# A change to a kernel

A Trainium2 kernel in Tile. Each change is traced through the code before it is run; then its result is given, and at the end why.

## The inputs

From the reference program:

~~~python
D_MODEL = 1024
BATCH = 1
SEQ = 1024
DEPTH = 2
DEC_BATCH = 8
DEC_SEQ = 8
PAST_LEN = 8192
PAGE_SIZE = 128
N_MIXERS = 2
N_A = (DEPTH + 1) // 2
N_B = DEPTH // 2
CONV_A = 3
CONV_B = 31
D_FF = ((8 * D_MODEL // 3 + 255) // 256) * 256
PLE_DIM = 256
RMS_EPS = 1e-6
LN_EPS = 1e-5
kernel_name = "hybrid_shortconv_conformer_decoder_step"
_first_inputs = setup_inputs
_narrow_inputs = setup_inputs
_drawn_inputs = setup_inputs
def setup_inputs(seed: int = 0) -> dict:
    key = jax.random.key(seed)
    ks = iter(jax.random.split(key, 40))
    f32 = jnp.float32
    D = D_MODEL
    def nrm(shape, scale):
        return jax.random.normal(next(ks), shape, f32) * scale
    def gain(shape):
        return 1.0 + nrm(shape, 0.01)
    return {
        "x_prompt": nrm((BATCH, SEQ, D), 1.0),
        "x_sample": nrm((DEC_BATCH, DEC_SEQ, D), 1.0),
        "p_prompt": nrm((DEPTH, BATCH, SEQ, PLE_DIM), 1.0),
        "p_sample": nrm((DEPTH, DEC_BATCH, DEC_SEQ, PLE_DIM), 1.0),
        "state_conv_a": nrm((N_A, DEC_BATCH, CONV_A - 1, D), 1.0),
        "state_conv_b": nrm((N_B, DEC_BATCH, CONV_B - 1, D), 0.5),
        "g_mix": gain((DEPTH, D)),
        "g_ffn": gain((DEPTH, D)),
        "g_ple": gain((DEPTH, D)),
        "g_final": gain((D,)),
        "a_w_in": nrm((N_A, D, 3 * D), D ** -0.5),
        "a_conv": nrm((N_A, CONV_A, D), CONV_A ** -0.5),
        "a_w_out": nrm((N_A, D, D), D ** -0.5),
        "b_w_pw1": nrm((N_B, D, 2 * D), D ** -0.5),
        "b_b_pw1": nrm((N_B, 2 * D), 0.01),
        "b_conv": nrm((N_B, CONV_B, D), CONV_B ** -0.5),
        "b_b_conv": nrm((N_B, D), 0.01),
        "b_ln_g": gain((N_B, D)),
        "b_ln_b": nrm((N_B, D), 0.01),
        "b_w_pw2": nrm((N_B, D, D), D ** -0.5),
        "b_b_pw2": nrm((N_B, D), 0.01),
        "ffn_w_gu": nrm((DEPTH, D, 2 * D_FF), D ** -0.5),
        "ffn_w_down": nrm((DEPTH, D_FF, D), D_FF ** -0.5),
        "ple_w_gate": nrm((DEPTH, D, D), D ** -0.5),
        "ple_w_proj": nrm((DEPTH, PLE_DIM, D), PLE_DIM ** -0.5),
    }
def setup_inputs(seed=0):
    import zlib
    import numpy as np
    out = dict(_first_inputs(seed))
    spreads = {}
    factors = {}
    for name, (base, spread) in spreads.items():
        noise = np.random.default_rng([zlib.crc32(name.encode()), seed]).standard_normal(out[name].shape)
        drawn = base * np.exp(spread * noise) if base else spread * noise
        out[name] = __import__('jax').numpy.asarray(drawn.astype(out[name].dtype))
    for name, factor in factors.items():
        out[name] = (out[name] * factor).astype(out[name].dtype)
    return out
def setup_inputs(seed=0):
    out = dict(_narrow_inputs(seed))
    wider = {'g_mix': 3.67,
     'g_ffn': 8.83,
     'g_ple': 12.0,
     'g_final': 6.4,
     'b_b_pw1': 5.84,
     'b_b_conv': 8.81,
     'b_ln_g': 12.0,
     'b_ln_b': 12.0,
     'b_b_pw2': 11.21}
    for name, times in wider.items():
        mean = out[name].mean()
        out[name] = (mean + times * (out[name] - mean)).astype(out[name].dtype)
    return out
def setup_inputs(seed=0):
    import zlib
    import numpy as np
    out = dict(_drawn_inputs(seed))
    spreads = {}
    factors = {'g_ple': 2.738}
    for name, (base, spread) in spreads.items():
        noise = np.random.default_rng([zlib.crc32(name.encode()), seed]).standard_normal(out[name].shape)
        drawn = base * np.exp(spread * noise) if base else spread * noise
        out[name] = __import__('jax').numpy.asarray(drawn.astype(out[name].dtype))
    for name, factor in factors.items():
        out[name] = (out[name] * factor).astype(out[name].dtype)
    return out
~~~

## The kernel

This version passes the check below. Parts that the changes do not touch are left out, as marked.

~~~python
from collections import deque
from contextlib import ExitStack
import math
import numpy as np
import concourse.bacc as bacc
import concourse.bass as bass
import concourse.tile as tile
from concourse import mybir
from concourse._compat import with_exitstack
from concourse.bass_utils import run_bass_kernel_spmd
F32 = mybir.dt.float32
F32R = mybir.dt.float32r
# ... lines 13 to 15 left out
P = 128
D = 1024
KD = D // P
# ... lines 19 to 22 left out
SEQ = 1024
NS = 8
LS = 8
T = SEQ + NS * LS
CA = 3
CB = 31
HALF = 512
TB = T - HALF
RMS_EPS = 1e-6
LN_EPS = 1e-5
POOL_TAPS = 7
# ... lines 34 to 36 left out
for _name, _n in (
    ("g_mix", 2 * KD), ("g_ffn", 2 * KD), ("g_ple", 2 * KD), ("g_final", KD),
# ... lines 39 to 44 left out
LA = CA - 1
LB = CB - 1
UA0_COLS = LA + SEQ + NS * (LA + LS)
SMP_A = LA + SEQ
UA_COLS = LB + HALF
UB_COLS = LB + HALF + NS * (LB + LS)
SMP_B = LB + HALF
# ... lines 52 to 57 stand in the diff
WH = KH * P
N_MIX = 4 * KD
N_UNITS_0 = N_MIX + 3 * KF
N_PLE = KD + KP
N_PW1 = 2 * KD
N_UNITS_1 = KD + 3 * KF + KD
N_UNITS = N_UNITS_0 + N_PLE + N_PW1 + KP + N_UNITS_1
class Group:
    def __init__(self, off, n, chunks, base, width):
        self.off, self.n, self.chunks, self.base, self.width = off, n, chunks, base, width
GJ = Group(0, T, [(0, 288), (288, 512), (800, 288)], 224, 1536)
GA = Group(0, HALF, [(0, HALF)], 0, 512)
GB = Group(HALF, TB, [(0, TB // 2), (TB // 2, TB // 2)], HALF - TB // 2, 1024)
GS = Group(0, T, [(0, TH // 2), (TH // 2, TH // 2)], HALF - TH // 2, 1024)
GB1 = Group(HALF, 320, [(0, 320)], 0, 512)
GB2 = Group(HALF + 320, TB - 320, [(0, TB - 320)], 0, 512)
def hidden_order(split):
    starts = np.cumsum([0] + split).tolist()
    ops = [("up", i) for i in range(split[0])]
    for b, n in enumerate(split):
        nxt = range(starts[b + 1], starts[b + 2]) if b + 1 < len(split) else range(0)
        if len(nxt):
            ops.append(("up", nxt[0]))
        ops.append(("down", b, starts[b], n))
        ops += [("up", i) for i in nxt[1:]]
# ... lines 83 to 92 left out
        self.engine, self.fixed, self.column, self.at = engine, fixed, column, 0.0
# ... lines 94 to 101 left out
        self.at = max(self.at, other.at)
# ... lines 103 to 109 left out
class Net:
    RAW, RING = 2, 3
    FIRST = slice(0, 2 * P), slice(2 * P, KD * P)
    def __init__(self, ctx, tc, xT, wall, pT, sa, sb, vecs, yT, sa_p, sa_s, sb_p, sb_s):
# ... lines 114 to 119 left out
        rest = list(range(N_UNITS - N_UNITS_1, N_UNITS))
        pw1 = middle[-N_PW1:]
        self.order = first + middle + middle[:-N_PW1] + proj[:1] + pw1 + proj[1:] + 2 * rest + rest[-KD:]
        self.raw, self.hi, self.lo = {}, {}, {}
# ... lines 124 to 126 left out
        self.pairs, self.cell = {}, {}
        self.to_stage = deque((u, i) for u in dict.fromkeys(self.order[len(first):]) for i in range(2))
        self.staged, self.staging, self.stage_raw = {}, None, deque()
        self.stage_slots, self.stage_at, self.stage_ends = None, 0.0, False
        self.bg = deque()
        self.spare = []
        self.slots = deque(["w"] * self.RING)
        self.shift_late = True
        self.sums_split = True
        self.lanes = [deque(), deque()]
        self.lane_cost = [0.0, HALF_TILE]
        self.pe_later = []
    def wtile(self, name, slot, dtype=F32):
        return self.pw.tile([P, KD * P], dtype, name=name, tag=f"w{slot}", bufs=1)
# ... lines 141 to 162 left out
    def prep_first(self, piece):
        nc = self.nc
        for u in range(2):
            if piece == 0:
                self.hi[u], self.lo[u] = self.wpair()
            c = self.FIRST[piece]
            nc.scalar.activation(self.hi[u][:, c], self.raw[u][:, c], AF.Copy)
            (nc.gpsimd if piece else nc.vector).tensor_tensor(
                self.lo[u][:, c], self.raw[u][:, c], self.hi[u][:, c].bitcast(F32), ALU.subtract)
        self.n_prep = 2
    def prep_to(self, n):
        nc = self.nc
        while self.n_prep < min(n, self.limit):
            u = self.n_prep
            self.fetch_to(u + 1)
            raw = self.raw.pop(u)
            kind = self.slots[0]
            self.slots.rotate(-1)
            if kind == "w":
                hi, lo = self.wpair()
            else:
                hi, lo = (
# ... lines 185 to 187 left out
            nc.scalar.activation(hi, raw, AF.Copy)
            if self.order[u] in self.staged:
                nc.sync.dma_start(lo.bitcast(F32), self.staged[self.order[u]])
            else:
                nc.gpsimd.wait(nc.scalar)
                nc.gpsimd.tensor_tensor(lo, raw, hi.bitcast(F32), ALU.subtract)
            self.hi[u], self.lo[u] = hi, lo
            self.n_prep += 1
            self.fetch_to(u + 1 + self.RAW + len(self.spare))
            self.hi.pop(u - len(self.slots), None)
            self.lo.pop(u - len(self.slots), None)
    def stage(self, flush=False):
        nc = self.nc
        if self.stage_slots is None or not flush and nc.tensor.at < self.stage_at:
            return
        self.stage_at = max(self.stage_at + self.STAGE_EVERY, nc.tensor.at - self.STAGE_EVERY / 2)
# ... lines 204 to 206 left out
        if done is not None:
            (u, i), lo = done
            if u not in self.staged:
                self.staged[u] = self.pd.tile([P, KD * P], F32, name=f"dlo{u}")
            nc.scalar.dma_start(self.staged[u][:, i * WH:(i + 1) * WH], lo)
        fetch = self.to_stage and not self.stage_ends
        if self.stage_raw and (len(self.stage_raw) == len(raws) - 2 or not fetch):
# ... lines 214 to 216 left out
            nc.scalar.activation(hi, raw, AF.Copy)
            nc.gpsimd.wait(nc.scalar)
            nc.gpsimd.tensor_tensor(raw.bitcast(F32R), raw, hi.bitcast(F32), ALU.subtract)
            self.staging = u, raw
        if fetch:
# ... lines 222 to 225 left out
            self.stage_raw.append(((u, i), raw))
    def stage_with(self, his=None, raws=None):
# ... lines 228 to 230 left out
        self.stage_slots, self.stage_at = his and (deque(his), deque(raws)), self.nc.tensor.at
        self.stage_ends = False
    def stage_tiles(self, pool, a, b):
        return [lambda name, dtype, i=i: pool.tile([P, WH], dtype, name=name, tag=f"s{i}", bufs=1) for i in range(a, b)]
    ORDER = "A11", "S2", "S3", "S1", "S4", "A12", "A22"
    ORDER_0 = "A11", "A12", "S2", "S3", "S1", "S4", "A22"
    def pair_fetch(self, i):
        raw = [self.wtile("wraw", k) for k in range(2)]
        self.pairs[i] = {
            n: t[:, c * WH:(c + 1) * WH] for t, n, c in zip(
                (raw[0], raw[0], raw[1], raw[1]), ("A11", "A12", "A21", "A22"), (0, 1, 0, 1))}
        for k, t in enumerate(raw):
            self.nc.sync.dma_start(t, self.wall[N_MIX + 2 * i + k])
    def pair_sums(self, i):
        nc = self.nc
        p = self.pairs[i]
        s = self.pws.tile([P, 4, WH], F32, name="ws", tag="s", bufs=1)
        for k in range(4):
            p[f"S{k + 1}"] = s[:, k]
        for d, a, b, op in ("S1", "A21", "A22", ALU.add), ("S2", "S1", "A11", ALU.subtract), (
                "S4", "A12", "S2", ALU.subtract), ("S3", "A11", "A21", ALU.subtract):
            nc.vector.tensor_tensor(p[d], p[a], p[b], op)
    def pair_cell(self, i, name):
        nc = self.nc
        pool, tag = self.ring[0]
        self.ring.rotate(-1)
        w = pool.tile([P, 2, WH], F32R, name="w7", tag=tag, bufs=1)
        src = self.pairs[i][name]
        nc.scalar.activation(w[:, 0], src, AF.Copy)
# ... lines 260 to 267 stand in the diff
                        ps[:, GS.base + c:GS.base + c + n], w[:, h, k * P:(k + 1) * P], x[:, part, c:c + n],
                        start=(k == 0 and i == 0), stop=(k == len(xs) - 1 and i == 2),
                    )
            self.stage()
    def block(self, g, ps, blk, x, first, last):
        u, s = divmod(blk, KD)
        whi = self.hi[u][:, s * P:(s + 1) * P]
        wlo = self.lo[u][:, s * P:(s + 1) * P]
        for i, (w, part) in enumerate(((whi, 0), (whi, 1), (wlo, 0))):
            for c, n in g.chunks:
                self.nc.tensor.matmul(
                    ps[:, g.base + c:g.base + c + n], w,
                    x[part][:, c:c + n] if isinstance(x, tuple) else x[:, part, c:c + n],
                    start=(first and i == 0), stop=(last and i == 2),
                )
    def psum(self, g):
        return self.pps.tile([P, max(g.width, self.PSW)], F32, name="ps", tag="ps")
    def item(self, g, rhs, mid=()):
        ps = self.psum(g)
        for k, x in enumerate(rhs):
            self.prep_to(self.blk // KD + len(self.slots))
            self.block(g, ps, self.blk, x, k == 0, k == len(rhs) - 1)
            self.blk += 1
            self.stage()
            for at, f in mid:
                if at == k:
                    f()
        self.nc.vector.wait(self.nc.tensor)
        return ps[:, g.base:g.base + g.n]
    def pair(self, g, rhs):
        ps = [self.psum(g) for _ in range(2)]
        self.prep_to(self.blk // KD + len(self.slots))
        for k, x in enumerate(rhs):
# ... lines 301 to 303 left out
        return [p[:, g.base:g.base + g.n] for p in ps]
# ... lines 305 to 313 left out
        live = [i for i in range(2) if self.lanes[i]]
# ... lines 315 to 324 left out
    def after(self, ahead=None):
        self.later()
        nc = self.nc
        while ahead is not None and max(
                nc.vector.at - ahead, nc.gpsimd.at - ahead - self.POOL_AHEAD) < nc.tensor.at:
            step = self.next_bg()
            if step is None:
                break
            step[1]()
    def drain(self):
        while True:
            step = self.next_bg()
            if step is not None:
                step[1]()
            elif self.pe_later:
# ... lines 340 to 342 left out
    def vec(self, name, j, n=1):
        c = _V[name] + j * n
        return self.v[:, c:c + n]
    def split(self, dst, src, scale=None):
        nc = self.nc
        nc.scalar.activation(dst[:, 0], src, AF.Copy, scale=1.0 if scale is None else scale)
        if scale is None:
            nc.vector.tensor_tensor(dst[:, 1], src, dst[:, 0].bitcast(F32), ALU.subtract)
        else:
            nc.vector.scalar_tensor_tensor(
                dst[:, 1], src, scale, dst[:, 0].bitcast(F32), ALU.mult, ALU.subtract)
    def tmp(self, g, name="t"):
        return self.pt.tile([P, self.TW], F32, name=name, tag="t")[:, :g.n]
    def hs(self, g, j):
        return self.h[j][:, g.off:g.off + g.n]
    def norm_split(self, g, j, gain, by_pool=False):
        if self.pYA is not None and g is GA:
            y = self.pYA.tile([P, 2, HALF], F32R, name="hna", tag="YA")
        else:
            y = self.pY.tile([P, 2, self.YW], F32R, name="hn", tag="Y")[:, :, :g.n]
        if by_pool:
            t = self.tmp(g, "hg")
            self.nc.scalar.activation(y[:, 0], self.hs(g, j), AF.Copy, scale=gain)
            self.nc.scalar.activation(t, self.hs(g, j), AF.Copy, scale=gain)
            self.nc.gpsimd.tensor_tensor(y[:, 1], t, y[:, 0].bitcast(F32), ALU.subtract)
# ... lines 368 to 381 stand in the diff
        if not self.sums_split:
            return [src]
        hi, lo = (
            self.pt.tile([P, self.TW], F32R, name=n, tag="t")[:, :g.n] for n in ("sh", "sl"))
        self.nc.scalar.activation(hi, src, AF.Copy)
        self.nc.vector.tensor_tensor(lo, src, hi.bitcast(F32), ALU.subtract)
        return hi, lo
    def ones_mm(self, ps, parts, c):
        for i, x in enumerate(parts):
            w = self.ones if len(parts) == 1 else self.ones_r
            self.nc.tensor.matmul(ps, w, x[:, c], start=(i == 0), stop=(i == len(parts) - 1))
    def rsqrt(self, v, out, g):
        nc = self.nc
        e = self.tmp(g, "nt")
# ... lines 396 to 398 left out
        nc.vector.scalar_tensor_tensor(out, e, 1.5, out, ALU.add, ALU.mult)
    def sum_p(self, g, parts, use):
        for i, (c, n) in enumerate(g.chunks):
            if not self.PSW:
                ps = self.pps.tile([P, 512], F32, name="st", tag=f"m{i % 2}", bufs=1)[:, :n]
            else:
                ps = self.pps.tile([P, self.PSW], F32, name="ps", tag="ps")[:, :n]
            self.ones_mm(ps, parts, slice(c, c + n))
            use(ps, slice(c, c + n))
    def rms(self, g, begin, end):
# ... lines 409 to 411 left out
        def two():
            v = self.sqacc if g is GJ else self.tmp(g, "nv")
            self.sum_p(g, self.parts, lambda ps, c: nc.vector.tensor_scalar(
                v[:, c], ps, 1.0 / D, RMS_EPS, ALU.mult, ALU.add))
            self.rsqrt(v, self.rg(g), g)
        return (begin, one), (end, two)
    def rg(self, g):
        return self.r[:, g.off:g.off + g.n]
    def add_h(self, g, j, ps, bias=None):
        h = self.hs(g, j)
        if bias is None:
            self.nc.vector.tensor_tensor(h, ps, h, ALU.add)
        else:
            self.nc.vector.scalar_tensor_tensor(h, ps, bias, h, ALU.add, ALU.add)
    def mixer_a(self, y):
        nc = self.nc
        g = GJ
        r = self.rg(g)
        self.r2 = self.pu0.tile([P, T], F32, name="r2", bufs=1)
        acts = {}
        def up(f):
            u = self.pu0.tile([P, UA0_COLS], F32, name="u0", tag="u0")
# ... lines 434 to 446 stand in the diff
                psb = self.item(g, y, self.rms(g, 1, 4))
                b = self.tmp(g)
                nc.scalar.activation(b, psb, AF.Copy)
                psb = b
                nc.vector.tensor_tensor(self.r2, r, r, ALU.mult)
            for o, i in ((u[:, LA:LA + SEQ], self.r2[:, :SEQ]), (usm[:, :, LA:], smp(self.r2[:, SEQ:]))):
                nc.gpsimd.tensor_tensor(o, o, i, ALU.mult)
            nc.sync.dma_start(self.sa_p[f], u[:, SEQ:SEQ + LA])
            nc.sync.dma_start(smp(self.sa_s[f]), usm[:, :, LS:])
            w = self.vec("a_conv", f, CA)
            q = self.tmp(g)
            for k in reversed(range(CA)):
                for o, i in ((q[:, :SEQ], u[:, k:k + SEQ]), (smp(q[:, SEQ:]), usm[:, :, k:k + LS])):
                    if k == CA - 1:
                        nc.scalar.activation(o, i, AF.Copy, scale=w[:, k:k + 1])
                    else:
                        nc.vector.scalar_tensor_tensor(o, i, w[:, k:k + 1], o, ALU.mult, ALU.add)
            nc.gpsimd.tensor_tensor(q, q, r, ALU.mult)
            if f:
                psb = self.item(g, y)
            nc.vector.tensor_tensor(q, psb, q, ALU.mult)
            a = self.pX.tile([P, 2, T], F32R, name="act", tag="X")
            self.split(a, q)
            acts[f] = a
        self.hidden(g, MIX_SPLIT, up, acts, js=MIX_J, last=self.mixer_end)
    def mixer_end(self, i, ps):
# ... lines 473 to 517 stand in the diff
            if op[0] == "up":
                up(op[1])
                continue
            _, b, k0, n = op
            for i, j in enumerate(js):
                ps = self.item(g, [acts[k0 + i] for i in range(n)])
                if last and b == len(split) - 1:
                    last(i, ps)
                    continue
                self.add_h(g, j, ps)
                if b == len(split) - 1:
                    out.append(self.norm_split(g, j, self.vec(gain, layer * KD + j)))
                    self.norm_stat(g, j)
                self.after(bg)
        return out
    def ffn0_up(self, early):
        nc = self.nc
        g, lo, up = GJ, slice(0, TH), slice(TH, T)
        r = self.rg(g)
        self.parts = [self.pt.tile([P, T], F32R, name=n, tag="t") for n in ("sh", "sl")]
        def halves():
            nc.scalar.activation(self.parts[0], self.sqacc, AF.Copy)
            nc.vector.tensor_tensor(self.parts[1], self.sqacc, self.parts[0].bitcast(F32), ALU.subtract)
        (_, _), (_, factors) = self.rms(g, 0, 0)
        for f in range(KF):
# ... lines 543 to 546 left out
            t, s = self.tmp(g), self.tmp(g, "s")
            def go(a, b):
                ps = self.psum(GS)
                self.product(ps, self.cell.pop((f, a)), [self.right[b, k] for k in range(KH)])
                return ps[:, GS.base:GS.base + TH]
            def add(d, a, b):
                nc.vector.tensor_tensor(d, a, b, ALU.add)
            def next_weights(m):
# ... lines 555 to 571 stand in the diff
                halves()
            next_weights(1)
            add(s[:, lo], go("S3", "T3"), t[:, up])
            next_weights(2)
            q = go("S1", "T1")
            if f == 0:
                factors()
            add(t[:, up], q, t[:, up])
            add(s[:, up], q, s[:, lo])
# ... lines 581 to 583 left out
            add(t[:, up], go("S4", "B22"), t[:, up])
            next_weights(4)
            if f:
                add(t[:, lo], go("A12", "B21"), t[:, lo])
# ... lines 588 to 590 left out
            nc.vector.tensor_tensor(s[:, up], s[:, up], r[:, up], ALU.mult)
            add(s[:, lo], go("A22", "T4"), s[:, lo])
            next_weights(6)
            nc.vector.tensor_tensor(s[:, lo], s[:, lo], r[:, lo], ALU.mult)
            nc.vector.tensor_tensor(t, t, s, ALU.mult)
            self.ad[f] = self.pd.tile([P, T], F32, name=f"ad{f}")
            nc.sync.dma_start(self.ad[f], t)
    def act_load(self, queue):
        f = len(self.acts)
        low, high = (pool.tile([P, T], F32R, name="act", tag=tag, bufs=1) for pool, tag in self.places.popleft())
        t = self.tmp(GJ, "ta")
        queue.dma_start(t, self.ad[f])
        self.acts.append((high, low))
        return t
    def act_split(self, f, t):
        high, low = self.acts[f]
        self.nc.scalar.activation(high, t, AF.Copy)
        self.nc.vector.tensor_tensor(low, t, high.bitcast(F32), ALU.subtract)
    def ffn0_down(self, swap):
        nc = self.nc
        g = GJ
        out, at = {GA: [], GB: []}, 0
# ... lines 613 to 620 stand in the diff
                self.add_h(g, j, self.item(g, self.acts[at:at + n]))
                if loads:
                    self.act_split(*loads.pop(0))
                if not last:
                    continue
                if j == 0:
                    swap()
                for q in out:
                    out[q].append(self.norm_split(q, j, self.vec("g_ple", j)))
                self.norm_stat(g, j)
            at += n
        return out[GA], out[GB]
    def ffn(self, g, layer, y, bg=None):
# ... lines 634 to 636 left out
        def up(f):
            t = self.tmp(g)
# ... lines 639 to 643 left out
            psg = self.item(g, y)
            if f == 0:
                psu = self.item(g, y, self.rms(g, *self.RMS_AT[g]))
                gate(psg)
            else:
                gate(psg)
                psu = self.item(g, y)
            nc.vector.tensor_tensor(t, psu, t, ALU.mult)
            a = self.pX.tile([P, 2, self.TW], F32R, name="act", tag="X")[:, :, :g.n]
            nc.scalar.activation(a[:, 0], t, AF.Copy)
            nc.vector.tensor_tensor(a[:, 1], t, a[:, 0].bitcast(F32), ALU.subtract)
            self.after(bg)
            acts[f] = a
        return self.hidden(g, FFN_SPLIT, up, acts, layer, "g_ple", bg)
    def load_p(self, g, layer):
        raw = [self.tmp(g, "praw") for _ in range(KP)]
# ... lines 660 to 662 left out
    def split_p(self, g, raw, pool):
        p = [pool.tile([P, 2, self.TW], F32R, name="p", tag="X")[:, :, :g.n] for _ in range(KP)]
        for k in range(KP):
            self.split(p[k], raw[k])
        return p
    def gate(self, g, ps):
        t = self.tmp(g)
# ... lines 670 to 672 left out
    def ple0(self, g, y, pool, by_pool, mids, bg=None, late=False):
# ... lines 674 to 676 left out
        norm = lambda j: out.append(self.norm_split(g, j, self.vec("g_mix", KD + j), j in by_pool))
        def proj(j, ps):
            nc.vector.tensor_tensor(t[j], ps, t[j], ALU.mult)
            nc.vector.tensor_tensor(self.hs(g, j), self.hs(g, j), t.pop(j), ALU.add)
            if j == KD - 1 and not late:
                norm(j)
            self.norm_stat(g, j)
        held = None
        for op, j in ple_order():
            if op == "gate":
                ps = self.item(g, y, mids.get(j, ()))
# ... lines 688 to 699 left out
            else:
                ps = self.item(g, p)
# ... lines 702 to 707 left out
    def proj1(self, p, items, bg, each=lambda i: None):
        nc = self.nc
        first, tiles = self.blk, sorted({j for j, _ in items})
        for j in tiles:
            self.pp[j] = self.pd.tile([P, T], F32, name=f"pp{j}")
        for i, (j, g) in enumerate(items):
            self.blk = first + KP * (j - tiles[0])
            ps = self.item(g, p[g])
            t = self.tmp(g)
            if g is GA:
                nc.vector.tensor_copy(t, ps)
            else:
                nc.scalar.activation(t, ps, AF.Copy)
# ... lines 721 to 723 left out
    def ple1(self, g, y, mids, bg=None, hold=0, last=False):
        nc = self.nc
        def load(j):
            if g is not GA:
                return self.plb[j][:, g.off - HALF:g.off - HALF + g.n]
            t = self.ppl.tile([P, TB], F32, name="pl", tag="pl", bufs=4)[:, :g.n]
            nc.sync.dma_start(t, self.pp[j][:, g.off:g.off + g.n])
            return t
        def add(j, t):
            nc.vector.tensor_tensor(t, t, pl.pop(j), ALU.mult)
            nc.vector.tensor_tensor(self.hs(g, j), self.hs(g, j), t, ALU.add)
            if not last or j < KD - 1:
                self.norm_stat(g, j)
            else:
                self.last_sq = self.tmp(g, "sq")
                nc.scalar.activation(self.last_sq, self.hs(g, j), AF.Square)
            if last:
                nc.scalar.activation(self.hs(g, j), self.hs(g, j), AF.Copy, scale=self.vec("g_final", j))
        pl = {j: load(j) for j in range(2)}
        held, gated = [], []
# ... lines 744 to 794 left out
    def conv(self, g, j, done=None):
# ... lines 796 to 804 left out
        rest = list(range(1 + POOL_TAPS, CB))
# ... lines 806 to 855 left out
    def ln_stats(self, g, j):
        nc = self.nc
        z = self.z(g, j)
        if j == 0:
            self.s1, self.s2, self.c = (
                self.pc.tile([P, TB], F32, name=n, tag=n, bufs=1)[:, :g.n] for n in ("s1", "s2", "c"))
# ... lines 862 to 864 left out
            def mean():
                self.shift_late = False
                self.sum_p(g, self.zparts, lambda ps, c: nc.scalar.activation(self.c[:, c], ps, AF.Copy, scale=1.0 / P))
                nc.gpsimd.tensor_tensor(z, z, self.c, ALU.subtract)
                nc.scalar.activation(self.s2, z, AF.Square)
                nc.scalar.activation(self.s1, z, AF.Copy)
            self.pe_later += [[1, begin], [2, mean]]
            return
        sq = self.tmp(g, "sq")
        nc.scalar.activation(sq, z, AF.Square)
        nc.gpsimd.tensor_tensor(self.s1, self.s1, z, ALU.add)
        nc.gpsimd.tensor_tensor(self.s2, self.s2, sq, ALU.add)
    def ln_factors(self, g, then):
        nc = self.nc
        mu = self.mu = self.pc.tile([P, TB], F32, name="mu", tag="c", bufs=1)[:, :g.n]
        rs = self.rs = self.pc.tile([P, TB], F32, name="rs", tag="rs", bufs=1)[:, :g.n]
# ... lines 881 to 886 left out
        def two():
            v, e = self.tmp(g, "nv"), self.tmp(g, "nm")
            nc.vector.tensor_tensor(e, mu, mu, ALU.mult)
            self.sum_p(g, self.parts_2, lambda ps, c: nc.vector.scalar_tensor_tensor(
                v[:, c], ps, 1.0 / D, e[:, c], ALU.mult, ALU.subtract))
            nc.vector.tensor_scalar(v, v, LN_EPS, None, ALU.add)
            self.rsqrt(v, rs, g)
            then()
        self.pe_later += [[1, halves_1], [2, one], [2, halves_2], [3, two]]
    def ln_apply(self, g, tiles, out, cost=0.7, by_pool=True):
        nc = self.nc
        def scale(j, pool, tag):
            z = self.z(g, j)
            (nc.gpsimd if by_pool else nc.vector).tensor_tensor(z, z, self.mu, ALU.subtract)
            nc.vector.tensor_tensor(z, z, self.rs, ALU.mult)
        def act(j, pool, tag):
            z = self.z(g, j)
            nc.scalar.activation(
                z, z, AF.Silu, scale=self.vec("b_ln_g", j), bias=self.vec("b_ln_b", j))
            out[j] = pool.tile([P, 2, TB], F32R, name="cact", tag=tag)[:, :, :g.n]
            nc.scalar.activation(out[j][:, 0], z, AF.Copy)
        def low(j, pool, tag):
            nc.vector.tensor_tensor(out[j][:, 1], self.z(g, j), out[j][:, 0].bitcast(F32), ALU.subtract)
        for i in range(len(tiles) + 2):
            for lag, c, f in ((0, cost, scale), (1, 0.1, act), (2, 0.7, low)):
                if 0 <= i - lag < len(tiles):
                    self.bg.append((c, lambda f=f, t=tiles[i - lag]: f(*t)))
    def pw2(self, g, act, bg=None, mid=()):
        x = [act[j] for j in range(KD)]
        y = []
        for j in range(KD):
            self.add_h(g, j, self.item(g, x, mid if j == 1 else ()), self.vec("b_b_pw2", j))
            y.append(self.norm_split(g, j, self.vec("g_ffn", KD + j)))
            self.norm_stat(g, j)
            self.after(bg)
        return y
    def final(self, g, j):
        h = self.hs(g, j)
        self.nc.vector.scalar_tensor_tensor(
            h, h, self.vec("g_final", j), self.rg(g), ALU.mult, ALU.mult)
        self.nc.sync.dma_start(self.yT[j][:, g.off:g.off + g.n], h)
    def finish(self, g):
        nc = self.nc
        v, r = self.tmp(g, "nv"), self.rg(g)
        nc.scalar.activation(v[:, 0:1], self.ones[:, 0:1], AF.Abs_reciprocal_sqrt)
        ps = self.psum(GB)[:, :g.n]
        nc.tensor.matmul(ps, self.ones, self.sqacc[:, g.off:g.off + g.n], start=True, stop=False)
        nc.tensor.matmul(ps, self.ones, self.last_sq, start=False, stop=True)
        nc.vector.tensor_scalar(v, ps, 1.0 / D, RMS_EPS, ALU.mult, ALU.add)
# ... lines 936 to 940 left out
    def run(self):
        nc, tc, ctx = self.nc, self.tc, self.ctx
        def pool(name, c=ctx, side="left", space=None, bufs=1):
            kw = {} if space is None else {"space": space}
            return c.enter_context(tc.tile_pool(name=name, bufs=bufs, side=side, reuse_waits="tile", **kw))
# ... lines 946 to 950 left out
        self.pw = pool("w")
        pst = pool("stat")
        self.r = pst.tile([P, T], F32, name="r")
        self.sqacc = pst.tile([P, T], F32, name="sqacc")
# ... lines 955 to 957 left out
        g0 = slice(_V["g_mix"], _V["g_mix"] + KD)
        nc.sync.dma_start(self.v[:, g0], self.vecs[:, g0])
        for j in range(KD):
            self.h[j] = ph.tile([P, T], F32, name=f"h{j}", tag=f"h{j}")
# ... lines 962 to 968 left out
        c_x, c_y, c_t, c_u, c_ps, c_st, c_y2 = (ExitStack() for _ in range(7))
        self.TW = self.YW = T
        self.PSW = 0
        self.pYA = None
        self.pd = pool("dram", space=bass.MemoryType.DRAM)
        self.pps = pool("ps_j", c_ps, space=PSUM, bufs=2)
        self.pY = pool("y_j", c_y, side="right", bufs=KD)
# ... lines 976 to 982 stand in the diff
        warm = self.pps.tile([P, 512], F32, name="st", tag="m0", bufs=1)[:, :P]
        for _ in range(self.WARM):
            nc.tensor.matmul(warm, self.ones, self.ones, start=True, stop=True)
        y = []
        for j in range(KD):
            y.append(self.norm_split(GJ, j, self.vec("g_mix", j)))
            if j < 2:
# ... lines 990 to 992 left out
            if j >= self.LAG:
                self.norm_stat(GJ, j - self.LAG, nc.vector)
        for j in range(KD - self.LAG, KD):
            self.norm_stat(GJ, j, nc.vector)
        def last_down():
# ... lines 998 to 1001 left out
            py = pool("y_16", c_y, side="right")
            py2 = pool("y_6", c_y2, side="right")
            self.cells = {}
            free = [(py, f"y{i}") for i in range(2 * KD)]
            for k in range(KH - 1):
                for n in ("B11", "T1"):
                    self.cells[n, k] = py2, f"z{len(self.cells)}"
            for k in range(KH - 1):
                for n in ("B21", "T2", "B22", "T3", "T4"):
                    self.cells[n, k] = free.pop(0)
# ... lines 1012 to 1027 stand in the diff
        self.pps = pool("ps_s", c_ps, space=PSUM, bufs=4)
# ... lines 1029 to 1034 stand in the diff
        self.places = deque(places[i % len(places)] for i in range(KF - DOWN_0[-1]))
        self.acts = []
        def early():
            self.n_raw = self.n_prep = N_MIX + 2 * KF
            self.blk = self.n_raw * KD
            self.limit = len(self.order)
            self.n_conv += 2
            self.fetch_to(self.n_raw + self.RAW)
            t = [self.act_load(nc.sync) for _ in range(DOWN_0[0])]
            self.prep_to(self.n_raw - self.RAW + 1)
            for f in range(DOWN_0[0]):
# ... lines 1046 to 1052 stand in the diff
        c_st.close()
        c_x.close()
        c_ps.close()
        c_ps = ExitStack()
        self.pps = pool("ps_d", c_ps, space=PSUM, bufs=2)
        self.PSW = 0
        px = pool("x_d", c_x)
        self.places += [[(px, f"x{2 * i}"), (px, f"x{2 * i + 1}")] for i in range(DOWN_0[-1])]
        at = [
            lambda name, dtype, i=i: py.tile([P, T], dtype, name=name, tag=f"y{i}", bufs=1)[:, :WH]
# ... lines 1063 to 1065 left out
        def swap():
# ... lines 1067 to 1071 left out
            self.pY = pool("y", side="right", bufs=KD)
            self.pYA = pool("y_a", c_ya, side="right", bufs=KD)
        ya, yb = self.ffn0_down(swap)
# ... lines 1075 to 1084 left out
        self.pt = pool("t", bufs=self.T_BUFS)
        self.pps = pool("ps_a0", c_ps, space=PSUM, bufs=6)
        self.PSW = GA.width
        ya = self.ple0(GA, ya, pool("p", c_p, bufs=2), (6,), {
# ... lines 1089 to 1095 left out
        self.pw1(GA, ya, self.BG_PW1A, lambda: self.ln_factors(GA, apply_a))
# ... lines 1097 to 1100 left out
        self.pX = pool("x", side="right", bufs=4)
        self.pps = pool("ps_b0", c_ps, space=PSUM, bufs=3)
# ... lines 1103 to 1106 left out
        def split(g):
            p[g] = self.split_p(g, raw[g], self.pX)
        yb, norm = self.ple0(GB, yb, self.pX, self.NORMS_POOL, {
            self.P_GATE: [(0, lambda: load(GA))], self.P_GATE + 1: [(4, lambda: split(GA))]}, self.BG_PLE, True)
        load(GB)
        self.pe_later.append([self.P_LATER, lambda: split(GB)])
        lower, upper = range(KD // 2), range(KD // 2, KD)
        at = np.cumsum([0] + self.NORMS_B).tolist()
# ... lines 1115 to 1117 left out
        self.pw1(GB, yb, self.BG_PW1B)
# ... lines 1119 to 1125 left out
        self.pps = pool("ps_a", c_ps, space=PSUM, bufs=5)
# ... lines 1127 to 1143 left out
        self.pps = pool("ps_b", space=PSUM, bufs=4)
        self.PSW = GB.width
        def finals(g, begin, end):
            def queue():
                for j in range(KD):
                    self.bg.append((0.7, lambda j=j: self.final(g, j)))
# ... lines 1150 to 1153 left out
        for j in range(KD):
            self.pe_later.append([6 + 2 * j, lambda j=j: nc.sync.dma_start(self.plb[j], self.pp[j][:, HALF:])])
        self.spare = [f"x{j}" for j in range(4, KD - 2)]
        self.slots.extendleft(["x", "x"])
        y = self.ffn(GB, 1, y, self.BG_B)
        self.ple1(GB1, [t[:, :, :GB1.n] for t in y], {1: self.rms(GB, 0, 4)}, hold=self.HOLD)
        one, two, three = finals(GB1, 3, 3)
        self.ple1(GB2, [t[:, :, GB1.n:] for t in y], {1: [one], 2: [two, three]}, bg=1.5, last=True)
        self.drain()
        self.finish(GB2)
# ... lines 1164 to 1170 stand in the diff
    RB_GATE = 4
    HOLD = 1
    POOL_AHEAD = 0.0
    NORMS = 7
    BG_PW1A = 4.0
    BG_PLE = 4.0
    BG_PW1B = 4.5
    P_GATE = 4
    NORMS_B = [0, 1, 1, 1, 1, 1, 2, 1]
    NORMS_POOL = (6,)
# ... lines 1181 to 1192 left out
_OUTS = {
    "yT": (KD, P, T), "sa_p": (KD, P, LA), "sa_s": (KD, P, NS * LA),
    "sb_p": (KD, P, LB), "sb_s": (KD, P, NS * LB),
}
def _blocks(w):
    k, m = w.shape
    return w.reshape(k // P, P, m // P, P).transpose(0, 2, 1, 3)
def _layout(i):
    f = {k: np.asarray(v) for k, v in i.items()}
    units = []
    def hidden(ups, down, split):
        for op in hidden_order(split):
            if op[0] == "up":
                for w, m in ups:
                    units.append(w[:, m + op[1]])
            else:
                _, _, k0, n = op
                units.append(down[k0:k0 + n].transpose(1, 0, 2, 3).reshape(-1, P, P))
    def ffn(layer):
        gu = _blocks(f["ffn_w_gu"][layer])
        hidden([(gu, 0), (gu, KF)], _blocks(f["ffn_w_down"][layer]), FFN_SPLIT)
    gate = [_blocks(w) for w in f["ple_w_gate"]]
    proj = [_blocks(w) for w in f["ple_w_proj"]]
    w_in = _blocks(f["a_w_in"][0])
    hidden([(w_in, KD), (w_in, 2 * KD), (w_in, 0)], _blocks(f["a_w_out"][0])[:, MIX_J], MIX_SPLIT)
    gu, down = _blocks(f["ffn_w_gu"][0]), _blocks(f["ffn_w_down"][0])
# ... lines 1219 to 1225 stand in the diff
    for j in range(KD):
        units += [w1[:, KD + j], w1[:, j]]
    units += [proj[1][:, j] for j in range(KD)]
    w2 = _blocks(f["b_w_pw2"][0])
    for j in range(KD):
        units.append(w2[:, j])
    ffn(1)
    units += [gate[1][:, j] for j in range(KD)]
    wall = np.concatenate(units, 0).reshape(N_UNITS, KD, P, P).transpose(0, 2, 1, 3).reshape(N_UNITS, P, KD * P)
    def tokens(prompt, sample):
        x = np.concatenate([prompt.reshape(SEQ, -1), sample.reshape(NS * LS, -1)], 0)
        return np.ascontiguousarray(x.T).reshape(-1, P, T)
    def state(s, n):
        pad = np.concatenate([s, np.zeros((NS, LS, D), s.dtype)], 1)
        return np.ascontiguousarray(pad.transpose(2, 0, 1)).reshape(KD, P, NS * (n + LS))
    def cols(v):
        return v.reshape(-1, P).T
    def taps(w):
        return w.reshape(-1, KD, P).transpose(2, 1, 0).reshape(P, -1)
    vecs = np.concatenate([
        cols(f["g_mix"]), cols(f["g_ffn"]), cols(f["g_ple"]), cols(f["g_final"]),
# ... lines 1247 to 1256 left out
def kernel(**inputs):
# ... lines 1258 to 1264 left out
    y = np.ascontiguousarray(r["yT"].reshape(D, T).T)
    def state(s, n):
        return np.ascontiguousarray(s.reshape(D, -1, n).transpose(1, 2, 0))[None]
    return (
        y[:SEQ].reshape(1, SEQ, D), y[SEQ:].reshape(NS, LS, D),
        state(r["sa_p"], LA), state(r["sa_s"], LA), state(r["sb_p"], LB), state(r["sb_s"], LB),
    )
~~~

## The check

Each version is built for the chip and then run in the instruction-level simulator with its race detector on. The run must end, and the outputs must be finite and agree with the reference within bounds. A version can fail by a data race, a semaphore race, a deadlock, NaN or inf, wrong values, a read of memory that it has not written, or a refusal by the build. The simulator fills memory that was never written with NaN and refuses most reads of bytes that still belong to an earlier tile. Tile gives a tile its slot at its first write; tiles of one tag take their slots in the order in which the code first writes them, while other ready work may be reordered; a deadlock over slots is found when the kernel is built.

## Change 1, to the kernel above

~~~diff
--- before.py
+++ after.py
@@ -52,6 +52,7 @@
 FFN_SPLIT = [3, 2, 2, 3, 3, 3, 3, 3]
 MIX_SPLIT = [2, 2, 4]
 MIX_J = [0, 4, 1, 5, 2, 6, 3, 7]
+DOWN_J = [3, 7, 1, 2, 4, 5, 0, 6]
 DOWN_0 = [2, 4, 4, 4, 4, 4]
 TH = T // 2
 KH = KD // 2
@@ -260,8 +261,9 @@
         (nc.gpsimd if name[0] == "A" else nc.vector).tensor_tensor(
             w[:, 1], src, w[:, 0].bitcast(F32), ALU.subtract)
         self.cell[i, name] = w
-    def product(self, ps, w, xs):
-        for k, x in enumerate(xs):
+    def product(self, ps, w, xs, ks=range(KD // 2)):
+        for k in ks:
+            x = xs[k]
             for i, (h, part) in enumerate(((0, 0), (0, 1), (1, 0))):
                 for c, n in GS.chunks:
                     self.nc.tensor.matmul(
@@ -368,14 +370,14 @@
         else:
             self.split(y, self.hs(g, j), gain)
         return y
-    def norm_stat(self, g, j, eng=None):
+    def norm_stat(self, g, j, eng=None, sq=None):
         nc = self.nc
         eng = eng or nc.gpsimd
         acc = self.sqacc[:, g.off:g.off + g.n]
         if j == 0:
             nc.scalar.activation(acc, self.hs(g, j), AF.Square)
         else:
-            sq = self.tmp(g, "sq")
+            sq = self.tmp(g, "sq") if sq is None else sq
             nc.scalar.activation(sq, self.hs(g, j), AF.Square)
             eng.tensor_tensor(acc, acc, sq, ALU.add)
     def halves(self, g, src):
@@ -434,13 +436,14 @@
             nc.gpsimd.memset(u[:, 0:LA], 0.0)
             nc.sync.dma_start(u[:, SMP_A:], self.sa[f])
             usm = smp(u[:, SMP_A:])
+            t = self.tmp(g)
             if f == 0:
                 psc, psh = self.pair(g, y)
-            else:
-                psc, psh = self.item(g, y), self.item(g, y)
+                nc.scalar.activation(t, psc, AF.Copy)
+            else:
+                nc.scalar.activation(t, self.item(g, y), AF.Copy)
                 self.stage_ends = f == KD - 1
-            t = self.tmp(g)
-            nc.scalar.activation(t, psc, AF.Copy)
+                psh = self.item(g, y)
             nc.vector.tensor_tensor(u[:, LA:LA + SEQ], psh[:, :SEQ], t[:, :SEQ], ALU.mult)
             nc.vector.tensor_tensor(usm[:, :, LA:], smp(psh[:, SEQ:]), smp(t[:, SEQ:]), ALU.mult)
             if f == 0:
@@ -473,45 +476,68 @@
         g, j = GJ, MIX_J[i]
         if i == 0:
             self.at_end[0]()
+        if i == KD - 2:
+            self.at_end[1]()
         if i == KD - 1:
-            self.at_end[1]()
+            self.at_end[2]()
         self.add_h(g, j, ps)
-        if self.rest:
-            self.rest.pop()()
         self.hd[j] = self.pd.tile([P, T], F32, name=f"hd{j}")
         self.nc.sync.dma_start(self.hd[j], self.h[j])
+        k = j - KH
+        pool, tag = self.cells["B11", KH - 1] if i % 2 == 0 and i else self.cells["T4", KH - 2]
+        stat = lambda: self.norm_stat(g, j, sq=i and pool.tile([P, T], F32, name="sq", tag=tag, bufs=1))
+        if i == KD - 1:
+            self.op_first(k)
+            self.at_end[3](0)
+            self.op_sums(k)
+            stat()
+            self.op_part("T2", k)
+            self.at_end[3](1)
+            self.op_part("T3", k - 1)
+            self.op_part("T3", k)
+            self.at_end[3](2)
+            for n in ("T1", "B22", "T4"):
+                for m in (k - 1, k):
+                    self.op_part(n, m)
+            return
         if i % 2:
-            self.operands(j - KH)
-        if i == KD - 1:
-            self.rest.pop()()
-        self.norm_stat(g, j, self.nc.vector)
+            self.op_first(k)
+        elif i:
+            self.op_sums(k + KH - 1)
+            self.op_part("T2", k + KH - 1)
+            if i < KD - 2:
+                for n in ("T3", "T1", "B22", "T4"):
+                    self.op_part(n, k + KH - 1)
+        stat()
         if i == KD - 3:
             self.pair_fetch(0)
-    def operands(self, k):
-        nc = self.nc
-        ha, hb = self.h[k], self.h[k + KH]
-        ga, gb = (self.vec("g_ffn", j) for j in (k, k + KH))
+    def op_put(self, name, k, src, scale=None):
+        pool, tag = self.cells[name, k]
+        x = self.right[name, k] = pool.tile([P, 2, TH], F32R, name="y7", tag=tag, bufs=1)
+        self.split(x, src, scale)
+    def op_first(self, k):
+        ya, yb = self.sums[k] = self.tmp(GJ, "ya"), self.tmp(GJ, "yb")
+        for name, y, j in ("B11", ya, k), ("B21", yb, k + KH):
+            gain = self.vec("g_ffn", j)
+            self.op_put(name, k, self.h[j][:, :TH], gain)
+            self.nc.scalar.activation(y, self.h[j], AF.Copy, scale=gain)
+    def op_sums(self, k):
+        ya, yb = self.sums[k]
         lo, up = slice(0, TH), slice(TH, T)
-        def put(name, src, scale=None):
-            pool, tag = self.cells[name, k]
-            x = self.right[name, k] = pool.tile([P, 2, TH], F32R, name="y7", tag=tag, bufs=1)
-            self.split(x, src, scale)
-        ya, yb = self.tmp(GJ, "ya"), self.tmp(GJ, "yb")
-        put("B11", ha[:, lo], ga)
-        nc.scalar.activation(ya, ha, AF.Copy, scale=ga)
-        put("B21", hb[:, lo], gb)
-        nc.vector.tensor_tensor(ya[:, lo], ya[:, up], ya[:, lo], ALU.subtract)
-        nc.scalar.activation(yb, hb, AF.Copy, scale=gb)
-        def rest():
-            nc.vector.tensor_tensor(ya[:, up], yb[:, up], ya[:, up], ALU.subtract)
-            nc.vector.tensor_tensor(yb[:, up], yb[:, up], ya[:, lo], ALU.subtract)
-            put("T2", yb[:, up])
-            put("T3", ya[:, up])
-            nc.vector.tensor_tensor(yb[:, lo], yb[:, lo], yb[:, up], ALU.subtract)
-            put("T1", ya[:, lo])
-            put("B22", hb[:, up], gb)
-            put("T4", yb[:, lo])
-        self.rest.append(rest)
+        sub = lambda d, a, b: self.nc.vector.tensor_tensor(d, a, b, ALU.subtract)
+        sub(ya[:, lo], ya[:, up], ya[:, lo])
+        sub(ya[:, up], yb[:, up], ya[:, up])
+        sub(yb[:, up], yb[:, up], ya[:, lo])
+    def op_part(self, name, k):
+        ya, yb = self.sums[k]
+        lo, up = slice(0, TH), slice(TH, T)
+        if name == "B22":
+            self.op_put(name, k, self.h[k + KH][:, up], self.vec("g_ffn", k + KH))
+            return
+        if name == "T4":
+            self.nc.vector.tensor_tensor(yb[:, lo], yb[:, lo], yb[:, up], ALU.subtract)
+        y, c = {"T1": (ya, lo), "T2": (yb, up), "T3": (ya, up), "T4": (yb, lo)}[name]
+        self.op_put(name, k, y[:, c])
     def hidden(self, g, split, up, acts, layer=0, gain=None, bg=None, js=range(KD), last=None):
         out = []
         for op in hidden_order(split):
@@ -555,17 +581,24 @@
                 i = f + 1
                 if i == KF:
                     return
-                m -= 1 if f else 2
+                m -= 2 if f < 2 else 1
                 if m == 0:
                     self.pair_sums(i)
                 for n in {1: self.ORDER[:3], 2: self.ORDER[3:5], 3: self.ORDER[5:6], 4: self.ORDER[6:]}.get(m, ()):
                     self.pair_cell(i, n)
                 if m == 4 and i + 1 < KF:
                     self.pair_fetch(i + 1)
-            nc.scalar.activation(t[:, lo], go("A11", "B11"), AF.Copy)
             if f == 0:
-                nc.scalar.activation(t[:, up], t[:, lo], AF.Copy)
-                add(t[:, lo], go("A12", "B21"), t[:, lo])
+                two = [(self.psum(GS), self.cell.pop((f, a)), [self.right[b, k] for k in range(KH)]) for a, b in (
+                    ("A11", "B11"), ("A12", "B21"))]
+                for ks in (range(KH - 1), range(KH - 1, KH)):
+                    for ps, w, x in two:
+                        self.product(ps, w, x, ks)
+                for c in lo, up:
+                    nc.scalar.activation(t[:, c], two[0][0][:, GS.base:GS.base + TH], AF.Copy)
+                add(t[:, lo], two[1][0][:, GS.base:GS.base + TH], t[:, lo])
+            else:
+                nc.scalar.activation(t[:, lo], go("A11", "B11"), AF.Copy)
             next_weights(0)
             add(t[:, up], go("S2", "T2"), t[:, lo] if f else t[:, up])
             if f == 0:
@@ -613,8 +646,9 @@
         for b, n in enumerate(DOWN_0):
             last = b == len(DOWN_0) - 1
             loads = []
-            for j in range(KD):
-                if not last and j < DOWN_0[b + 1]:
+            for i in range(KD):
+                j = i if b else DOWN_J[i]
+                if not last and i < DOWN_0[b + 1]:
                     loads.append((len(self.acts), self.act_load(nc.scalar)))
                 if b == len(DOWN_0) - 2 and j == KD - 3:
                     self.stage_ends = True
@@ -976,7 +1010,7 @@
         self.pt = pool("t_j", c_t, bufs=4)
         self.pX = pool("x_j", c_x, bufs=4)
         self.pu0 = pool("u0", c_u, bufs=2)
-        self.hd, self.ad, self.right, self.rest = {}, {}, {}, []
+        self.hd, self.ad, self.right, self.sums = {}, {}, {}, {}
         p = pool("stage_m", c_st)
         self.stage_with(self.stage_tiles(p, 0, 2), self.stage_tiles(p, 2, 6))
         self.stage_at = self.STAGE_FROM
@@ -1012,16 +1046,26 @@
             self.cells["B11", KH - 1] = free.pop(0)
             for n, j in ("B21", 0), ("T1", 4), ("T2", 1), ("B22", 5), ("T3", 2), ("T4", 6):
                 self.cells[n, KH - 1] = ph, f"h{j}"
+        def before_last():
+            self.ring = deque([(self.pw, f"w{i}") for i in (4, 7, 2, 5, 3, 6)])
+            self.pair_cell(0, "A11")
+            self.pair_cell(0, "A12")
         def last_item():
             c_x.close()
             self.pws = pool("w2", c_x)
-            self.ring = deque([(self.pw, f"w{i}") for i in (4, 7, 2, 5, 3, 6)] + [(self.pws, f"c{i}") for i in range(4)])
-            self.pair_cell(0, "A11")
-            self.pair_cell(0, "A12")
-            self.pair_sums(0)
-            for n in self.ORDER_0[2:]:
-                self.pair_cell(0, n)
-        self.at_end = last_down, last_item
+            self.ring = deque([(self.pw, f"w{i}") for i in (2, 5, 3, 6)] + [
+                (self.pws, f"c{i}") for i in range(4)] + [(self.pw, f"w{i}") for i in (4, 7)])
+        def sums(i):
+            if i == 0:
+                self.pair_sums(0)
+                self.pair_cell(0, "S2")
+            elif i == 1:
+                self.pair_cell(0, "S3")
+                self.pair_cell(0, "S1")
+            else:
+                self.pair_cell(0, "S4")
+                self.pair_cell(0, "A22")
+        self.at_end = last_down, before_last, last_item, sums
         self.mixer_a(y)
         c_ps.close()
         c_ps = ExitStack()
@@ -1029,6 +1073,7 @@
         self.PSW = GS.width
         p = pool("stage_u", c_st)
         self.stage_with(self.stage_tiles(p, 0, 1), self.stage_tiles(p, 1, 5))
+        self.stage_at += self.STAGE_LATE
         py, py2 = self.cells["T2", 0][0], self.cells["B11", 0][0]
         places = [[(py2, f"z{2 * i}"), (py2, f"z{2 * i + 1}")] for i in range(3)]
         places += [[(py, f"y{2 * i}"), (py, f"y{2 * i + 1}")] for i in range(5)]
@@ -1046,7 +1091,7 @@
                 self.act_split(f, t[f])
             for j in range(KD):
                 self.h[j] = ph.tile([P, T], F32, name=f"h{j}", tag=f"h{j}")
-            for j in 3, 7, 1, 2, 4, 5, 0, 6:
+            for j in DOWN_J:
                 nc.sync.dma_start(self.h[j], self.hd[j])
         self.ffn0_up(early)
         self.stage_with()
@@ -1164,7 +1209,8 @@
     RMS_AT = {GJ: (0, 2), GA: (3, 6), GB: (1, 4)}
     T_BUFS = 5
     COST_B = 1.6
-    STAGE_EVERY = 3.9
+    STAGE_EVERY = 3.75
+    STAGE_LATE = 25.0
     STAGE_FROM = 30.0
     LAG = 3
     WARM = 12
@@ -1219,7 +1265,7 @@
     for i in range(KF):
         units += [gu[:, i], gu[:, KF + i]]
     for k0, n in zip(np.cumsum([0] + DOWN_0), DOWN_0):
-        units.append(down[k0:k0 + n].transpose(1, 0, 2, 3).reshape(-1, P, P))
+        units.append(down[k0:k0 + n][:, range(KD) if k0 else DOWN_J].transpose(1, 0, 2, 3).reshape(-1, P, P))
     for op, j in ple_order():
         units.append((gate if op == "gate" else proj)[0][:, j])
     w1 = _blocks(f["b_w_pw1"][0])
~~~

### Trace

1. The hunks, in order.
 - `DOWN_J`: a new constant.
 - `product`: gains `ks`.
 - `norm_stat`: gains `sq`.
 - `up`: the copy of `psc` into `t` moves ahead of the second `item`.
 - `mixer_end`/`operands`: split into `op_first`, `op_sums`, `op_part`. Squares go to cell tags, and adds move to GpSimd.
 - `ffn0_up`: `next_weights` offset, and the first two products interleaved over two PSUM tiles.
 - `ffn0_down`: order of b = 0.
 - `run`: `self.sums`, `before_last`, a rotated ring, `sums(i)`, `STAGE_LATE`, the `h` reload order now written as `DOWN_J`.
 - Constants: `STAGE_EVERY` 3.75, `STAGE_LATE` 25.
 - `_layout`: the down blocks of k0 = 0 reordered.

2. `product`: does a partial `ks` break accumulation? `start=(k == 0 and i == 0)` and `stop=(k == len(xs) - 1 and i == 2)` with len(xs) = 4. Pass one runs k = 0..2 and pass two k = 3, so each tile gets one start and one stop. The GS chunks land at columns 240..511 and 512..783, so each bank holds one group. The tiles of `two` are separate 4096-byte slots, two banks each; four slots fill the eight banks. The Trainium skill's PSUM page says a start flag clears bits over its own bank and quadrants, so interleaving A11 and A12 disturbs neither. Closed.

3. `t` in `ffn0_up`, f = 0. `t[:, lo]` and `t[:, up]` both get the A11 product from PSUM, then A12 is added to `lo`. The old code copied `lo` to `up` before the add, so the values are the same. The add has one PSUM input. `S2` then adds to `t[:, up]`. Both halves exist before any read.

4. `up`: for f > 0, ACT writes `t` from the first item before the second item is traced. Both branches write all of `t` before the DVE reads it, and `psh` is defined in both. PSUM slots free earlier than before.

5. Algebra of the operands. `op_sums`: ya.lo = ya.up − ya.lo; ya.up = yb.up − ya.up; yb.up = yb.up − ya.lo. `T4` first does yb.lo −= yb.up. This matches the removed lines. T2 and T3 are read after `op_sums` and change nothing.

6. Which k is treated when? MIX_J is 0,4,1,5,2,6,3,7. i=1,3,5 call `op_first(0,1,2)`. Even i has k = i/2 − 4, so `k + KH - 1` = i/2 − 1: i=2 and i=4 complete k = 0 and 1, and i=6 does sums and T2 for k = 2. At i=7, `op_first(3)`, sums 3, T2 3, T3 of 2 and 3, then T1, B22, T4 of 2 and 3. All seven operands for four k are written. At i=0 neither branch fires.

7. Tag `t` has four slots. ya2, yb2 come at i=5 and ya3, yb3 at i=7, and all four can be live because the square no longer takes one. k = 1 finished at i=4, so op_first(3) finds slots. `ffn0_up` then needs `t`, parts and `s`; their first writes follow the last reads of those tiles. No wait points forward.

8. Does the square's cell collide? `cells["T4", 2]` is y14 and `cells["B11", 3]` is y15; both exist after `at_end[0]` at i=0. y14 holds squares at i=1,3,5,7, and T4 of k = 2 is written after `stat()` of i=7. y15 holds squares at i=2,4,6, and `op_first(3)` writes B11 later, at i=7. 1088 floats equal [2, 544] floats. Every old reader is traced before the new tile, so slots release. For i=0, `sq=0` reaches the branch `j == 0`, which never uses it.

9. Cells in `h` tags for k = 3, against late readers of the old `h`. B21→h0 (last read i=1), T2→h1 (i=3), T3→h2 (i=5), T1→h4 (B22 of 0, i=2), B22→h5 (i=4), T4→h6. h6 is read by B22 of k = 2 at i=7; the loop puts both B22 before both T4, so the read precedes the reuse. B22 of 3 reads h7, which is not a cell. The `hd` stores and squares come earlier too.

10. `before_last` at i=6: are w4 and w7 still feeding item 7? Each unit is eight blocks and each item of the last batch takes four. Unit 31 serves items 6 and 7, unit 30 items 4 and 5, unit 29 items 2 and 3. Three pairs rotate. `wpair` is left out, so the tag map is not printed; the old ring order 4,7,2,5,3,6 fits oldest first (29, 30, 31), and 31 mod 3 = 1 gives (3,6) if pairs start at (2,5). On that mapping, 4 and 7 are free. The raws come from `pair_fetch(0)` at i=5, before the read.

11. Ring after the replacement. A11→w4, A12→w7, then S2→w2, S3→w5, S1→w3, S4→w6, A22→c0, next c1, c2, c3, w4: the same cycle as before. `self.pws` is opened by `at_end[2]` before `at_end[3](0)` calls `pair_sums(0)`, and item 7 has already read the acts freed by `c_x.close()`.

12. `m -= 2 if f < 2`. For f = 1 the cells come at calls 3 to 6; `next_weights(6)` is printed unconditionally, and the old offset 1 already used calls 3 and 5 at f = 1. Pair 2 takes ring positions 4,5,6,7,8,9,0. Positions 4..6 were read in f = 0; 7 (A11), 8 (S2), 9 (S3), 0 (S1) are consumed before their calls 4, 4, 5, 6. All seven exist before f = 2, and `pair_fetch(3)` follows the last raw reader.

13. Down order. `_layout` permutes columns with DOWN_J only for k0 = 0; `ffn0_down` uses `DOWN_J[i]` only for b = 0. The transpose puts output tile outer, k inner, matching each item. Loads count on i. `swap` at j = 0 occurs in the last b, where j = i.

14. Staging. The new constants and the earlier `stage_ends` shift which halves are staged when. `to_stage` keeps its place between windows. Whether a unit could end with one half staged rests on left-out lines; the printed ones show the two halves adjacent and show no failure.

15. Engines. GpSimd adds `acc` and `sq`, both in SBUF, so its lack of PSUM access does not matter. Tile orders the shared `sqacc`; `halves` reads it after the last square.

16. Nothing traced fails. The riskiest new access is the early refill of w4 and w7 at i=6, closed by unit 29's last use in item 3 under the rotation the ring order shows. Residual doubt lies in `wpair` and staging parity. The forecast is a pass.

Verdict before the run: it passes the check (chance of passing: 82 in 100).

### Result

The version passed the check. It also gave the right result on a Trainium2 chip.

## Why change 1 passed

A near version deadlocked:

~~~text
DeadlockException: Deadlock detected!
Tile sq_3564 (needed by I-3565, InstActivation from kernel.py::100) is waiting for a slot of tag 't' of pool 't_j' (bufs=4); all of that tag's slots are held by ya_3427, ya_3543, yb_3428, yb_3544.
Tile wraw_3618 (needed by I-3620, InstDMACopy from kernel.py::244) is waiting for a slot of tag 'w1' of pool 'w' (bufs=1); all of that tag's slots are held by wraw_3441.
If the tiles on a line above must be live at the same time, raise bufs= for their tag or give some of them another tag.
  line 1306, in kernel: with tile.TileContext(nc) as tc:
~~~

From that version to this one:

~~~diff
--- before.py
+++ after.py
@@ -371,5 +371,5 @@
             self.split(y, self.hs(g, j), gain)
         return y
-    def norm_stat(self, g, j, eng=None):
+    def norm_stat(self, g, j, eng=None, sq=None):
         nc = self.nc
         eng = eng or nc.gpsimd
@@ -378,5 +378,5 @@
             nc.scalar.activation(acc, self.hs(g, j), AF.Square)
         else:
-            sq = self.tmp(g, "sq")
+            sq = self.tmp(g, "sq") if sq is None else sq
             nc.scalar.activation(sq, self.hs(g, j), AF.Square)
             eng.tensor_tensor(acc, acc, sq, ALU.add)
@@ -485,9 +485,11 @@
         self.nc.sync.dma_start(self.hd[j], self.h[j])
         k = j - KH
+        pool, tag = self.cells["B11", KH - 1] if i % 2 == 0 and i else self.cells["T4", KH - 2]
+        stat = lambda: self.norm_stat(g, j, sq=i and pool.tile([P, T], F32, name="sq", tag=tag, bufs=1))
         if i == KD - 1:
             self.op_first(k)
             self.at_end[3](0)
             self.op_sums(k)
-            self.norm_stat(g, j)
+            stat()
             self.op_part("T2", k)
             self.at_end[3](1)
@@ -507,5 +509,5 @@
                 for n in ("T3", "T1", "B22", "T4"):
                     self.op_part(n, k + KH - 1)
-        self.norm_stat(g, j)
+        stat()
         if i == KD - 3:
             self.pair_fetch(0)
@@ -1252,5 +1254,5 @@
             else:
                 _, _, k0, n = op
-                units.append(down[k0:k0 + n][:, range(KD) if k0 else DOWN_J].transpose(1, 0, 2, 3).reshape(-1, P, P))
+                units.append(down[k0:k0 + n].transpose(1, 0, 2, 3).reshape(-1, P, P))
     def ffn(layer):
         gu = _blocks(f["ffn_w_gu"][layer])
~~~

The place that could most easily have broken is pool `t_j`, whose tag `t` has `bufs=4`. At i = 5 `op_first(2)` takes two slots for `ya`, `yb`. At i = 7 `op_first(3)` takes the other two, and T3, T1 and T4 of k = 2 are traced only after `stat()`, so all four stay held there.

The passing version gives the square a tile of a cell tag, `pool.tile([P, T], F32, name="sq", tag=tag, bufs=1)`, and `norm_stat` uses it through `sq = self.tmp(g, "sq") if sq is None else sq`. At i = 7 the tag is that of `cells["T4", KH - 2]`, whose operand is written after the square has been added.

The near version called `self.norm_stat(g, j)`, so the square was a fifth tile of `t`. Its message says so: `sq_3564` waits for tag `t`, held by `ya_3427, ya_3543, yb_3428, yb_3544`, which are likely the k = 2 and k = 3 pairs. The message settles the slot shortage; it does not print the rest of the cycle. The second line, `wraw_3618` waiting for `wraw_3441`, is likely downstream of it. The other line that differs, in `_layout`, only orders weight blocks with numpy before the run; it takes no slot and has no part in the deadlock. The rule, four slots and tiles of one tag first written in code order, comes from the code and the stated check.

The trace in hindsight. Step 7 decided it: "all four can be live because the square no longer takes one". Recounted, two tiles at i = 5 and two at i = 7 fill the four slots. Step 8 closed the borrowed cells: y14 at i = 1, 3, 5, 7 and y15 at i = 2, 4, 6.



Step 10 rested on the left-out `wpair` and guessed that pairs start at (2,5); step 14 rested on left-out staging lines. The passing run shows that neither breaks this version, but does not confirm the assumed map. The final weighing named the w4 and w7 refill as the riskiest access; the near version's run points to tag `t` instead.

To carry over. When a change lets the temporaries of two iterations overlap in one tag, count the live tiles at the widest point against `bufs`, including scratch tiles that a helper such as `norm_stat` takes through `tmp`.
